# A change to a kernel

A Trainium2 kernel in raw Bass. Each change is traced through the code before it is run; then its result is given, and at the end why.

## The inputs

From the reference program:

~~~python
D_MODEL = 1024
BATCH = 1
SEQ = 256
DEPTH = 2
N_MIXERS = 4
D_FF = 2816
NORM_EPS = 1e-6
ROPE_THETA = 500000.0
ROPE_FRACTION = 4
BLOCK = 128
NEG_INF = -1e30
SWA_HEADS = 16
SWA_KV_HEADS = 2
SWA_HEAD_DIM = 64
SWA_WINDOW = 128
GDN_HEADS = 8
GDN_HEAD_DIM = 128
GDN_CONV = 4
GDN_CHUNK = 64
SSD_D_INNER = 2 * D_MODEL
SSD_HEAD_DIM = 64
SSD_HEADS = SSD_D_INNER // SSD_HEAD_DIM
SSD_GROUPS = 4
SSD_STATE = 128
SSD_CONV = 4
SSD_CHUNK = 128
DIL_PATTERN = ((128, 1), (512, 4), (2048, 16))
DIL_HEADS = 16
DIL_KV_HEADS = 4
DIL_HEAD_DIM = 64
kernel_name = "hybrid_interleaved_swa_gdn_ssd_dilated"
~~~

The reference program's inputs, by name, type and shape:

~~~text
x: float32 [1, 256, 1024]
positions: int32 [1, 256]
l0_norms: float32 [6, 1024]
l0_ffn_w_in: float32 [2, 1024, 5632]
l0_ffn_w_out: float32 [2, 2816, 1024]
a_w_in: float32 [1024, 1280]
a_b_in: float32 [1280]
a_sinks: float32 [16]
a_w_out: float32 [1024, 1024]
l1_norms: float32 [6, 1024]
l1_ffn_w_in: float32 [2, 1024, 5632]
l1_ffn_w_out: float32 [2, 2816, 1024]
b_w_in: float32 [1024, 4112]
b_conv_w: float32 [4, 3072]
b_A_log: float32 [8]
b_dt_bias: float32 [8]
b_norm: float32 [128]
b_w_out: float32 [1024, 1024]
l2_norms: float32 [6, 1024]
l2_ffn_w_in: float32 [2, 1024, 5632]
l2_ffn_w_out: float32 [2, 2816, 1024]
c_w_in: float32 [1024, 5152]
c_conv_w: float32 [4, 3072]
c_conv_b: float32 [3072]
c_dt_bias: float32 [32]
c_A_log: float32 [32]
c_D: float32 [32]
c_norm: float32 [2048]
c_w_out: float32 [2048, 1024]
l3_norms: float32 [6, 1024]
l3_ffn_w_in: float32 [2, 1024, 5632]
l3_ffn_w_out: float32 [2, 2816, 1024]
d_w_in: float32 [1024, 4608]
d_w_out: float32 [1024, 1024]
~~~

## The kernel

This version passes the check below. Parts that the changes do not touch are left out, as marked.

~~~python
from contextlib import ExitStack
import numpy as np
import concourse.bass as bass
from concourse import mybir
F32 = mybir.dt.float32
F32R = mybir.dt.float32r
I32 = mybir.dt.int32
ALU = mybir.AluOpType
ACT = mybir.ActivationFunctionType
AX = mybir.AxisListType
P = 128
D = 1024
KT = D // P
TT = 2
S = TT * P
# ... lines 16 to 22 left out
UNIT = 2048
NH, KVH, DH = 16, 2, 64
# ... lines 25 to 31 left out
GH, GD = 8, 128
HG = 4
NG = GH // HG
TAPS = 4
KBANK = [3, 3, 4, 5]
DBANK = [3, 0, 4, 5]
# ... lines 38 to 48 stand in the diff
UBASE = [sum(UNITS[s] for s in STAGES[:n]) for n in range(len(STAGES) + 1)]
TBASE = [sum(INPUTS[s] for s in STAGES[:n]) for n in range(len(STAGES) + 1)]
OUT_INPUTS = [TBASE[n] + 1 for n, s in enumerate(STAGES) if s != "ffn"]
FFN_OF = {n: i for i, n in enumerate(n for n, s in enumerate(STAGES) if s == "ffn")}
COEF = [0.5, 1.0, 0.5, 0.5, 1.0, 0.5]
CHUNKS = {1: (1024, "k"), 2: (1536, "k"), 3: (0, "q"), 4: (512, "q"), 5: (2048, "v"), 6: (2560, "v"),
# ... lines 55 to 58 left out
def build(nc, x, positions, l0_norms, l0_ffn_w_in, l0_ffn_w_out, a_w_in, a_b_in, a_sinks, a_w_out,
# ... lines 60 to 63 left out
    with ExitStack() as ctx:
        def sb(name, shape, dt=F32):
            return ctx.enter_context(nc.sbuf_tensor(name, shape, dt))
        def sem(name):
            return ctx.enter_context(nc.semaphore(name))
# ... lines 69 to 82 left out
        ident = sb("ident", [P, P])
# ... lines 84 to 95 left out
        nm = sb("minus_rowmax", [P, TT, NH])
        rl = sb("row_sums", [P, TT, NH])
# ... lines 98 to 104 stand in the diff
        dinv = sb("diag_inverse", [P, B * B])
        dprod = sb("diag_product", [P, 64])
        cw = sb("conv_w", [P, TAPS * CT])
        alog = sb("a_log", [P, GH])
        dtb = sb("dt_bias", [P, GH])
        small = sb("gdn_small", [P, 20, TT, GH])
        PS = ctx.enter_context(nc.psum_tensor("banks", [P, 8, 512], F32))
# ... lines 112 to 138 left out
        Wm = view(6144, 2 * GH, P)
        Tm = view(8192, 2 * GH, P)
        khT = view(10240, GH, S)
        zs = view(12288, TT, D)
        stage = view(14336, TT, 512)
# ... lines 144 to 149 stand in the diff
        a1v = [view(9216 + 512 * hg, 512) for hg in range(NG)]
        ov = [khat[:, 0, :], vb[:, 0, :]]
        osqv = [khat[:, 1, :], view(11264, D)]
        lasth, lastl = xh[:, KT - 2:KT, :], xl[:, KT - 2:KT, :]
        baT = cacc[0:2 * GH, 0, :]
        Nm = xg[:, :, :].rearrange("p t d -> p (t d)").rearrange("p (b n) -> p b n", b=4)
# ... lines 156 to 175 left out
        dve_own, pool_own = sem("dve_own"), sem("pool_own")
# ... lines 177 to 188 left out
        tap_done, conv_step, conv_done, chan_done = (
# ... lines 190 to 192 left out
        qss_done, rq_done, v_done, z_done, kd_done = (
            sem("q_sumsq"), sem("q_scale"), sem("v_beta"), sem("z_silu"), sem("k_decayed"))
# ... lines 195 to 205 stand in the diff
        oss_done, ro_done = sem("o_sumsq"), sem("o_scale")
        def own(eng, s):
            n = [0]
            def link(ins, wait=True):
                n[0] += 1
                ins.then_inc(s, 1)
                if wait:
                    eng.wait_ge(s, n[0])
                return n[0]
# ... lines 215 to 225 left out
            return 4 + t if c == 1 else 2 + t if c == 2 else (2 * (c - 3) + t) % 3
        def bc(ap, n):
# ... lines 228 to 233 stand in the diff
        @block.sync
        def _(sp):
# ... lines 236 to 297 left out
        def _(pool):
# ... lines 299 to 302 left out
            def select(v, op, fill, base, pattern, mult):
                link(pool.affine_select(out=v, in_=v, compare_op=op, fill=fill, base=base, pattern=pattern,
                                        channel_multiplier=mult))
# ... lines 306 to 311 left out
            for c0 in (0, 256):
                select(smask[:, c0:c0 + P], ALU.is_ge, NEG, 0, [[-1, P]], 1)
            select(smask[:, P:2 * P], ALU.is_gt, NEG, 0, [[1, P]], -1)
            link(pool.memset(cumU[:], 1.0))
            select(cumU[:], ALU.is_ge, 0.0, 0, [[1, P]], -1)
# ... lines 317 to 328 stand in the diff
            for i in range(HALF):
                last = pool.memset(es[:, 0, i:i + 1], float(freq[i]))
# ... lines 331 to 362 left out
            def parity():
# ... lines 364 to 375 left out
                pool.tensor_scalar(even[:], even[:], -1.0, None, ALU.mult).then_inc(consts, 1)
# ... lines 377 to 421 left out
            def gdn():
# ... lines 423 to 439 left out
                def decays():
                    pool.wait_ge(gc_done, 2)
                    pool.tensor_tensor(sm[10], sm[10], sm[9], ALU.subtract).then_inc(gdl, 1)
                def k_scale(c):
                    hs = slice((c - 1) * HG, c * HG)
                    pool.wait_ge(kss_done, 2 * c)
                    for t in range(TT):
                        power(small[:, 15, t, hs], small[:, 14, t, hs], 1.0, EPS, HG).then_inc(rk_done, 1)
                        pool.wait_ge(rk_done, 2 * (c - 1) + t + 1)
                def q_squares(c):
                    for i in range(4):
                        pool.wait_ge(chan_done, 4 * (c - 1) + i + 1)
# ... lines 452 to 460 left out
                def g_mask(b):
                    hg, t = divmod(b, 2)
                    pool.tensor_tensor(Tm[:, 4 * b:4 * b + 4, :], rows(lowS[:], HG),
                                       bc(small[:, 8, t, hg * HG:hg * HG + HG], P), ALU.mult).then_inc(gm_done, 1)
                def cut_decay(b):
                    pool.wait_ge(n_done, b + 1)
                    v = PTm[:, b, :].rearrange("p (h f) -> p h f", h=HG)
                    pool.affine_select(out=v, in_=v, compare_op=ALU.is_ge, fill=0.0, base=0,
                                       pattern=[[0, HG], [1, P]], channel_multiplier=-1).then_inc(d_cut, 1)
# ... lines 470 to 475 left out
                pool.memset(Wm, 0.0).then_inc(wt0_zero, 1)
                pool.wait_ge(d_ps, 4)
                pool.memset(Tm, 0.0).then_inc(wt0_zero, 1)
# ... lines 479 to 485 left out
                q_squares(4)
                q_scale(3)
# ... lines 488 to 504 stand in the diff
                    hs = slice(hg * HG, hg * HG + HG)
# ... lines 506 to 508 left out
                    link(power(r, r, 1.0 / GD, EPS, HG))
# ... lines 510 to 532 left out
        def _(act):
# ... lines 534 to 537 left out
            def hi(u, c, n=UNIT):
                if isinstance(u, int) and u >= total:
                    return
                third = (u - c % 3) // 3 if isinstance(u, int) else None
                act.wait_ge(raw_in[c % 3], 32 * (third + 1))
                if u >= SLOTS:
                    act.wait_ge(w_used, u - SLOTS + 1)
                act.activation(whi[:, c % 3, 0:n], raw[:, c % 3, 0:n], ACT.Copy).then_inc(w_hi, 1)
            def hi_half(u, c, k):
# ... lines 547 to 550 left out
                act.activation(whi[:, c % 3, at], raw[:, c % 3, at], ACT.Copy).then_inc(w_hi if k else half_hi, 1)
            def hi_loop(base, j, c):
                act.wait_ge(raw_in[c % 3], j * 32 + 32 * (base // 3 + c // 3 + 1))
                act.wait_ge(w_used, j * 3 + (base + c - SLOTS + 1))
                act.activation(whi[:, c % 3, :], raw[:, c % 3, :], ACT.Copy).then_inc(w_hi, 1)
# ... lines 556 to 564 left out
            def turned(ti, m):
                t, h = order(ti, m)
                act.wait_ge(xT_ps, 4 * ti + m + 1)
                if ti in TBASE:
# ... lines 569 to 571 left out
                    for k in range(4):
                        col = 2 * KT * n + 4 * h + k
# ... lines 574 to 577 left out
                scale = gcol[:, COLS - 1:COLS] if ti == OUT_INPUTS[1] else 1.0
                act.activation(xh[:, 4 * h:4 * h + 4, t * P:(t + 1) * P], heads(PS[:, 6 + h, :]),
                               ACT.Copy, scale=scale).then_inc(xT_hi, 1)
            def square_y(n, t):
                tile_done(act, t, y_ready, n + 1, UBASE[n + 1])
                act.wait_ge(xsq[t], n + 1)
                for h in range(2):
                    act.activation(junk[:, t, h * 512:h * 512 + 512], PS[:, 2 * t + h, :], ACT.Square,
                                   scale=1.0 / (32 * COEF[n]), accum_out=yss[:, t, h:h + 1]).then_inc(ysq, 1)
            def first_piece(k):
# ... lines 588 to 592 left out
                act.activation(whi[:, 0, at], raw[:, 0, at], ACT.Copy).then_inc(first_hi if k < 3 else w_hi, 1)
            def second_piece(i):
# ... lines 595 to 599 left out
                act.activation(whi[:, 1, at], raw[:, 1, at], ACT.Copy).then_inc(w_hi if i else second_hi, 1)
# ... lines 601 to 631 left out
            def ffn(n):
                f, base = FFN_OF[n], UBASE[n]
                def silu(j, banks=HBANK):
                    for t in range(TT):
# ... lines 636 to 641 left out
                        act.activation(sg[:, t, :], PS[:, banks[t], 0:FC], ACT.Silu,
                                       scale=rstd[:, t:t + 1]).then_inc(silu_done, 1)
# ... lines 644 to 667 left out
            def swa(n):
# ... lines 669 to 673 left out
                def turn(e):
                    act.wait_ge(sT_ps, e + 1)
                    if e == 0:
                        act.activation(kT.rearrange("p k s -> p (k s)"), PS[:, 6, :], ACT.Copy).then_inc(sT_done, 1)
                    else:
                        act.activation(qT[:, 2 * e - 2:2 * e, :].rearrange("p k s -> p (k s)"),
                                       PS[:, QBANK[e], :], ACT.Copy).then_inc(sT_done, 1)
# ... lines 681 to 708 left out
            def gdn(n):
# ... lines 710 to 714 left out
                def turn_k(e):
                    hg, t = divmod(e, 2)
                    act.wait_ge(kT_ps, e + 1)
                    act.activation(khT[:, hg * HG:hg * HG + HG, t * P:(t + 1) * P], heads(PS[:, KBANK[e], :]),
                                   ACT.Copy).then_inc(kT_done, 1)
                def rows_of(c, t):
# ... lines 721 to 723 left out
                    act.activation(stage[:, t, :], PS[:, chunk_bank(c, t), :], ACT.Copy,
                                   scale=rstd[:, t:t + 1]).then_inc(ch_evac, 1)
                def z_of(c, t):
                    tile_done(act, t, ch_ready, c, base + 2 * c + 1)
                    act.activation(zs[:, t, (c - 7) * 512:(c - 6) * 512], PS[:, chunk_bank(c, t), :],
                                   ACT.Silu, scale=rstd[:, t:t + 1]).then_inc(z_done, 1)
                def first_tap(c):
                    for i in range(4):
                        act.wait_ge(fT_ready, 2 * (c - 1) + i // 2 + 1)
                        if c > 1:
                            act.wait_ge(chan_done, 4 * (c - 2) + i + 1)
                        tile = CHUNKS[c][0] // P + i
                        act.activation(cacc[:, i, :], PS[:, 6 + i // 2, (i % 2) * S:(i % 2 + 1) * S], ACT.Copy,
                                       scale=cw[:, 3 * CT + tile:3 * CT + tile + 1]).then_inc(tap_done, 1)
# ... lines 738 to 743 left out
                def channels(c):
                    kind, hg = CHUNKS[c][1], (CHUNKS[c][0] % D) // 512
                    for i in range(4):
# ... lines 747 to 750 left out
                        act.activation(dst, cacc[:, i, :], ACT.Silu).then_inc(chan_done, 1)
                def pack(b):
                    act.wait_ge(n_done, b + 1)
                    nm = heads(Nm[:, b, :])
                    for q in range(4):
                        at = slice(32 * q, 32 * q + 32)
# ... lines 757 to 771 stand in the diff
                        act.wait_ge(bT_ready, 2 * (c - 1) + t + 1)
                        act.activation(vb[:, t, hg * 512:hg * 512 + 512], PS[:, 4 + t, :], ACT.Copy).then_inc(v_done, 1)
# ... lines 774 to 779 stand in the diff
                        (rows_of if c <= 6 else z_of)(c, 0)
# ... lines 781 to 810 left out
                        channels(5)
# ... lines 812 to 824 stand in the diff
                        act.activation(f(4), f(0), ACT.Exp, scale=-1.0).then_inc(gate_exp, 1)
# ... lines 826 to 832 left out
                    if s in (4, 6):
# ... lines 834 to 853 stand in the diff
                def sumsq(t, hg, v):
                    for i in range(HG):
                        h = hg * HG + i
# ... lines 857 to 876 left out
        def _(pe):
# ... lines 878 to 1031 left out
            def swa(n):
                base, ti = UBASE[n], TBASE[n]
                vcol = QC + P
                def turn_q(e):
                    for i in range(2):
                        for t in range(TT):
                            pair = 2 * e - 2 + i
# ... lines 1039 to 1104 left out
                pe.transpose(PS[:, 3, 0:TAPS * CT], cwr[0:TAPS * CT, :],
                             ident[0:TAPS * CT, 0:TAPS * CT]).then_inc(cw_ps, 1)
# ... lines 1107 to 1136 left out
            def gdn(n):
                base, ti = UBASE[n], TBASE[n]
                g_flat = small[:, 8, :, :].rearrange("p t h -> p (t h)")
                def col(i):
                    return slice(i * P, (i + 1) * P)
                def four(bank, lhs, rhs, start=True):
                    for i in range(HG):
                        last = pe.matmul(PS[:, bank, col(i)], lhs(i), rhs(i), start=start, stop=True)
                    return last
# ... lines 1146 to 1155 left out
                def turn_back(c):
                    pe.wait_ge(chan_done, 4 * c)
                    free = {1: (ch_evac, 2), 2: (kh_done, 2), 3: (n_done, 1), 4: (n_done, 3), 5: (qss_done, 2),
                            6: (v_done, 2)}[c]
                    pe.wait_ge(*free)
                    if c == 5:
                        pe.wait_ge(n_done, 4)
                    if CHUNKS[c][1] == "q":
                        pe.wait_ge(qsq_done, 4 * (c - 2))
                        for t in range(TT):
                            for i in range(4):
                                last = pe.matmul(PS[:, c, 4 * t + i:4 * t + i + 1], rT[:, i, t * P:(t + 1) * P],
                                                 ones[:, 0:1], start=True, stop=True)
                            last.then_inc(bT_ready, 1)
                    else:
                        for t in range(TT):
                            for i in range(4):
                                last = pe.transpose(PS[:, 4 + t, col(i)], rT[:, i, t * P:(t + 1) * P], ident[:])
                            last.then_inc(bT_ready, 1)
# ... lines 1175 to 1183 left out
                def decay(b):
# ... lines 1185 to 1187 left out
                    four(DBANK[b], lambda i: Tm[:, 4 * b + i, :], lambda i: cumU[:]).then_inc(d_ps, 1)
# ... lines 1189 to 1195 left out
                def kq(b):
                    hg, t = divmod(b, 2)
                    tok = slice(t * P, (t + 1) * P)
                    pe.wait_ge(*{0: (qss_done, 1), 1: (conv_done, 24), 2: (conv_done, 24), 3: (p_done, 1)}[b])
# ... lines 1200 to 1205 stand in the diff
                pe.wait_ge(w_lo, base + 2)
                pe.wait_ge(xT_lo, 4 * ti + 2)
# ... lines 1208 to 1222 left out
                for s in range(3, PROJ_UNITS):
# ... lines 1224 to 1229 left out
                    if h == 0 and c == 6:
                        pe.wait_ge(n_done, 2)
# ... lines 1232 to 1250 left out
                        kk(3)
                    if s == 11:
# ... lines 1253 to 1260 stand in the diff
                        pe.wait_ge(z_done, 1)
                    wide(s, 1, PS[:, chunk_bank(c, 1), :], 512, 4, 4 * h, h == 0, h == 1).then_inc(w_used, 1)
                    if s == 3:
                        pe.wait_ge(ba_cols, 1)
                        for t in range(TT):
                            last = pe.transpose(PS[:, 1, t * n2:(t + 1) * n2], baT[:, t * P:(t + 1) * P],
                                                ident[0:n2, 0:n2])
                        last.then_inc(ba_ps, 1)
                    if s % 2 and 1 <= (s - 1) // 2 <= 6:
# ... lines 1270 to 1275 stand in the diff
                        turn_back(4)
                    if s == 9:
                        kk(0)
# ... lines 1279 to 1342 stand in the diff
                pe.wait_ge(kd_done, 1)
                for hg in range(NG):
                    pe.wait_ge(c3["vn0"], hg + 1)
# ... lines 1346 to 1351 stand in the diff
                    four(6 + hg, lambda i: khT[:, hg * HG + i, P:S], lambda i: NM[:, hg, col(i)]).then_inc(c3["zp"], 1)
                for hg in range(NG):
                    four(hg, lambda i: gqT[:, hg * HG + i, P:S], lambda i: NM[:, hg, col(i)]).then_inc(c3["ap"], 1)
# ... lines 1355 to 1360 stand in the diff
                    pe.wait_ge(c3["vn1"], hg + 1)
                    four(4 + hg, lambda i: PTm[:, 2 * hg + 1, col(i)], lambda i: vn1v[hg][:, col(i)]
# ... lines 1363 to 1371 left out
        def _(dve):
            link = own(dve, dve_own)
            def lo(u, c):
                if isinstance(u, int) and u >= total:
                    return
                dve.wait_ge(w_hi, u + 1)
                dve.tensor_tensor(wlo[:, c % 3, :], raw[:, c % 3, :], whi[:, c % 3, :], ALU.subtract).then_inc(w_lo, 1)
            def lo_half(u, c, k):
                dve.wait_ge(w_hi, u + 1)
                at = slice(k * UNIT // 2, (k + 1) * UNIT // 2)
                ins = dve.tensor_tensor(wlo[:, c % 3, at], raw[:, c % 3, at], whi[:, c % 3, at], ALU.subtract)
                if k:
                    ins.then_inc(w_lo, 1)
            def turned(ti, m):
                t, h = order(ti, m)
                dve.wait_ge(xT_hi, 4 * ti + m + 1)
                if ti in TBASE:
                    n = TBASE.index(ti)
                    for k in range(4):
                        col = 2 * KT * n + 4 * h + k
# ... lines 1392 to 1398 left out
                if ti == OUT_INPUTS[1]:
                    dve.scalar_tensor_tensor(out=xl[at], in0=heads(PS[:, 6 + h, :]), scalar=gcol[:, COLS - 1:COLS],
                                             in1=xh[at], op0=ALU.mult, op1=ALU.subtract).then_inc(xT_lo, 1)
                    return
                dve.tensor_tensor(xl[at], heads(PS[:, 6 + h, :]), xh[at], ALU.subtract).then_inc(xT_lo, 1)
# ... lines 1404 to 1497 left out
            def swa(n):
                base = UBASE[n]
                scale = -DH ** -0.5
                def masked(h):
                    dve.wait_ge(s_ready, h + 1)
                    if h >= 2:
                        dve.wait_ge(p_ready, h - 1)
                    for t, cols in enumerate((slice(0, P), slice(P, 384))):
                        dve.tensor_tensor_reduce(out=sc[:, h % 2, cols], in0=PS[:, h % 2, cols],
                                                 in1=smask[:, cols], scale=scale, scalar=nsink[:, h:h + 1],
                                                 op0=ALU.add, op1=ALU.min,
                                                 accum_out=nm[:, t, h:h + 1]).then_inc(s_masked, 1)
# ... lines 1510 to 1557 left out
            def gdn(n):
# ... lines 1559 to 1581 left out
                def conv(c):
                    for pair in range(2):
                        at = {}
                        for k in range(1, TAPS):
                            for i in (2 * pair, 2 * pair + 1):
                                if k == 1:
                                    dve.wait_ge(tap_done, 4 * (c - 1) + 2 * pair + 2)
                                else:
                                    dve.wait_ge(dve_own, at[i])
                                col = (TAPS - 1 - k) * CT + CHUNKS[c][0] // P + i
# ... lines 1592 to 1599 left out
                def n_of(b):
# ... lines 1601 to 1608 left out
                    last.then_inc(n_done, 1)
                def p_of(b):
                    dve.wait_ge(d_cut, b + 1)
                    dve.wait_ge(kq_ps, b + 1)
                    dve.tensor_tensor(PTm[:, b, :], PS[:, QKBANK[b], :], PTm[:, b, :], ALU.mult
                                      ).then_inc(p_done, 1)
                def by_block(k):
                    return diag[:, k, :].rearrange("p (m h i) -> p i m h", m=2 * GH, h=2)
                def by_matrix(k):
                    return diag[:, k, :].rearrange("p (i m h) -> p i m h", i=B, m=2 * GH)
                x = dinv[:].rearrange("p (i r) -> p i r", i=B)
                def diagonal():
                    dve.wait_ge(packed, 4)
                    link(dve.transpose(by_matrix(1), by_block(0)))
                    v = diag[:, 1, :].rearrange("p (i h r) -> p i h r", i=B, h=2)
                    dve.wait_ge(consts, 1)
# ... lines 1625 to 1627 left out
                def solve(j0, j1):
                    if j0 == 1:
                        dve.memset(dinv[:, 0:B * B:B + 1], 1.0)
                    for j in range(j0, j1):
                        n = B - 1 - j
                        d = dprod[:, 0:n * j].rearrange("p (i r) -> p i r", i=n)
                        link(dve.tensor_tensor(d, x[:, j:j + 1, 0:j].to_broadcast([P, n, j]),
                                               x[:, j + 1:B, j:j + 1].to_broadcast([P, n, j]), ALU.mult))
                        link(dve.tensor_tensor(x[:, j + 1:B, 0:j], x[:, j + 1:B, 0:j], d, ALU.add))
                def spread():
# ... lines 1638 to 1650 stand in the diff
                    if s == 2:
                        dve.wait_ge(w_used, base + 3)
                        dve.tensor_copy(baT, PS[0:2 * GH, 0, 0:S]).then_inc(ba_cols, 1)
# ... lines 1654 to 1678 left out
                    if s == 12:
                        lo(base + 15, 15)
                    if s == 13:
                        conv(6)
                        lo(base + 16, 16)
# ... lines 1684 to 1693 stand in the diff
                        dve.wait_ge(ba_ps, 1)
                        for t in range(TT):
                            at = t * 2 * GH
                            dve.tensor_scalar(small[:, 0, t, :], PS[:, 1, at:at + GH], rstd[:, t:t + 1], None,
                                              ALU.mult)
                            dve.tensor_scalar(small[:, 1, t, :], PS[:, 1, at + GH:at + 2 * GH], rstd[:, t:t + 1],
# ... lines 1700 to 1702 left out
                    if s in (3, 5, 7):
# ... lines 1704 to 1724 stand in the diff
                def output(t, hg):
                    hs, cols = part_of(hg)
                    dve.wait_ge(ro_done, 2 * t + hg + 1)
                    dve.tensor_tensor(heads(xg[:, t, cols]), heads(ov[t][:, cols]), bc(small[:, 19, t, hs], GD),
                                      ALU.mult).then_inc(xg_ready, 1)
                def new_values(t, hg, bank, dst, p_, done):
                    hs, cols = part_of(hg)
                    dve.wait_ge(c3[p_], hg + 1)
                    dve.tensor_tensor(heads(dst), heads(PS[:, bank + hg, :]), bc(small[:, 12, t, hs], GD), ALU.mult
# ... lines 1734 to 1739 stand in the diff
                    dve.wait_ge(oss_done, hg + 1)
                    dve.tensor_tensor(khat[:, 0, cols], PS[:, 2 + hg, :], zs[:, 0, cols], ALU.mult
                                      ).then_inc(c3["o0"], 1)
                for hg in range(NG):
# ... lines 1744 to 1767 left out
                dve.wait_ge(gated1, NG)
# ... lines 1769 to 1801 left out
~~~

## The check

Each version is built for the chip and then run in the instruction-level simulator with its race detector on. The run must end, and the outputs must be finite and agree with the reference within bounds. A version can fail by a data race, a semaphore race, a deadlock, NaN or inf, wrong values, a read of memory that it has not written, or a refusal by the build. The simulator fills memory that was never written with NaN and refuses most reads of bytes that still belong to an earlier tile.

## Change 1, to the kernel above

~~~diff
--- before.py
+++ after.py
@@ -38,11 +38,11 @@
 NBANK = [3, 0, 4, 5]
 QKBANK = [3, 6, 7, 3]
 CT = 3 * GH
-LEVELS = (16, 32)
-NLEV = len(LEVELS) + 1
 B = 16
 COLS = 12 * KT + 1
 TOP, LOW = slice(0, 64), slice(64, 128)
+STRIPS = [slice(32 * q, 32 * q + 32) for q in range(4)]
+PAIRS = ((STRIPS[0], STRIPS[1]), (STRIPS[2], STRIPS[3]))
 STAGES = ["ffn", "swa", "ffn", "ffn", "gdn", "ffn"]
 UNITS = {"ffn": 3 * STEPS, "swa": 9, "gdn": 21}
 INPUTS = {"ffn": 1, "swa": 2, "gdn": 2}
@@ -98,7 +98,7 @@
         es = sb("exp_sink", [P, TT, NH])
         cumU = sb("upper_ones", [P, P])
         lowS = sb("lower_ones", [P, P])
-        lvl = sb("level_masks", [P, NLEV - 1, P])
+        lvl = sb("level_mask", [P, P])
         even = sb("even_rows", [P, 2])
         bmask = sb("block_mask", [P, B, 2, B])
         diag = sb("diag_blocks", [P, 3, 2 * B * B])
@@ -144,6 +144,8 @@
         Dm = view(14336, 2, 512)
         cacc = view(15360, 4, S)
         NM = view(15360, 2, 512)
+        Wp = diag[:, 1, :].rearrange("p (m c) -> p m c", m=2 * GH)
+        Tp = diag[:, 2, :].rearrange("p (m c) -> p m c", m=2 * GH)
         rT = view(16384, 4, S)
         R1 = view(16384, 2, 512)
         vn1v = [view(8192 + 512 * hg, 512) for hg in range(NG)]
@@ -195,11 +197,12 @@
         kT_ps, kT_done = sem("kT_psum"), sem("kT_done")
         gm_done, d_ps, d_exp, d_cut = sem("g_masked"), sem("decay_psum"), sem("decay_exp"), sem("decay_cut")
         kk_ps, n_done, kq_ps, p_done = sem("kk_psum"), sem("n_done"), sem("kq_psum"), sem("p_done")
-        consts, packed, unpacked, wt0_zero, wt0_done = (
-            sem("gdn_consts"), sem("diag_packed"), sem("diag_turned_back"), sem("wt_zeroed"), sem("wt_init"))
-        nm_ready = sem("masked_n")
-        y_ps, y_cp, wt_ps, wt_done = sem("y_psum"), sem("y_copied"), sem("wt_psum"), sem("wt_updated")
-        w_ps, w_cp = sem("w_turned_psum"), sem("w_turned")
+        consts, packed, unpacked, wt0_zero = (
+            sem("gdn_consts"), sem("diag_packed"), sem("diag_turned_back"), sem("wt_zeroed"))
+        n16_ready = sem("n_masked_in_place")
+        y_ps, y_cp, prod_ps, t_done = sem("y_psum"), sem("y_copied"), sem("products_psum"), sem("tw_updated")
+        w32_done, t_spread, w_spread = (
+            sem("w32_quarters"), sem("t_unpacked"), [sem(f"w_unpacked{t}") for t in range(TT)])
         c3 = {k: sem("c3_" + k) for k in ("vn0p", "vn0", "o0p", "o0", "s1p", "s1", "zp", "r1", "ap", "a1",
                                          "vn1p", "vn1", "bp", "o1")}
         gated1 = sem("o_gated1")
@@ -228,6 +231,10 @@
             return ap.unsqueeze(2).to_broadcast([P, ap.shape[1], n])
         def rows(ap, n):
             return ap.unsqueeze(1).to_broadcast([P, n, ap.shape[1]])
+        def of_tile(m, t):
+            return m.rearrange("p (g t i) c -> p t g i c", g=NG, t=TT)[:, t, :, :, :]
+        def by_matrix4(ap):
+            return ap.rearrange("p (g i c) -> p g i c", g=NG, i=HG)
         def heads(ap, n=HG):
             return ap.rearrange("p (h d) -> p h d", h=n)
         block = ctx.enter_context(nc.Block())
@@ -317,12 +324,10 @@
             link(pool.memset(lowS[:], 1.0))
             select(lowS[:], ALU.is_gt, 0.0, 0, [[-1, P]], 1)
             link(pool.memset(lvl[:], 0.0))
-            for i, b in enumerate(LEVELS):
-                nb = P // (2 * b)
-                v = lvl[:, i, :].rearrange("p (B h r) -> p B h r", h=2, r=b)[:, :, 1, :]
-                link(pool.memset(v, 1.0))
-                select(v, ALU.is_ge, 0.0, 0, [[-2 * b, nb], [0, b]], 1)
-                select(v, ALU.is_ge, 0.0, b - 1, [[2 * b, nb], [0, b]], -1)
+            v = lvl[:].rearrange("p (B h r) -> p B h r", h=2, r=B)[:, :, 1, :]
+            link(pool.memset(v, 1.0))
+            select(v, ALU.is_ge, 0.0, 0, [[-2 * B, P // (2 * B)], [0, B]], 1)
+            select(v, ALU.is_ge, 0.0, B - 1, [[2 * B, P // (2 * B)], [0, B]], -1)
             link(pool.memset(bmask[:], 1.0))
             select(bmask[:], ALU.is_ge, 0.0, 0, [[1, B], [0, 2], [-1, B]], 0)
             freq = (500000.0 ** (-np.arange(0, ROT, 2, dtype=np.float32) / ROT)).astype(np.float32)
@@ -488,17 +493,20 @@
                 cut_decay(2)
                 cut_decay(3)
                 q_scale(4)
-                def masked(q):
-                    level, b = divmod(q, 4)
-                    if q == 0:
-                        pool.wait_ge(chan_done, 24)
-                        pool.wait_ge(n_done, 4)
-                    elif q >= 2:
-                        pool.wait_ge(y_ps, q - 1)
-                    pool.tensor_tensor(heads(NM[:, q % 2, :]), heads(Nm[:, b, :]), rows(lvl[:, level, :], HG),
-                                       ALU.mult).then_inc(nm_ready, 1)
-                for q in range(4 * len(LEVELS)):
-                    masked(q)
+                pool.wait_ge(packed, 4)
+                for at in STRIPS:
+                    v = Nm[at].rearrange("p b (i c) -> p (b i) c", i=HG)[:, :, at]
+                    pool.tensor_tensor(v, v, lvl[at, at].unsqueeze(1).to_broadcast([32, 2 * GH, 32]), ALU.mult
+                                       ).then_inc(n16_ready, 1)
+                for t in range(TT):
+                    pool.wait_ge(t_done, t + 1)
+                    for at in STRIPS[0:2]:
+                        last = pool.tensor_copy(of_tile(Tm[at, :, at], t), of_tile(Tp[at], t))
+                    last.then_inc(t_spread, 1)
+                for pair in (STRIPS[2:4], STRIPS[0:2]):
+                    for at in pair:
+                        last = pool.tensor_copy(of_tile(Wm[at, :, at], 1), of_tile(Wp[at], 1))
+                    last.then_inc(w_spread[1], 1)
                 link(pool.tensor_tensor(sm[14], sm[17], sm[17], ALU.mult))
                 for m in range(2 * NG):
                     t, hg = divmod(m, NG)
@@ -757,15 +765,6 @@
                         last = act.activation(diag[at, 0, 128 * b:128 * b + 128].rearrange("p (m c) -> p m c", m=HG),
                                               nm[at, :, at], ACT.Copy)
                     last.then_inc(packed, 1)
-                def unpack():
-                    act.wait_ge(wt0_zero, 2)
-                    for k, m in enumerate((Wm, Tm)):
-                        act.wait_ge(unpacked, k + 1)
-                        for q in range(4):
-                            at = slice(32 * q, 32 * q + 32)
-                            last = act.activation(m[at, :, at],
-                                                  diag[at, 1 + k, :].rearrange("p (m c) -> p m c", m=2 * GH), ACT.Copy)
-                        last.then_inc(wt0_done, 1)
                 def v_rows(c):
                     hg = (CHUNKS[c][0] % D) // 512
                     for t in range(TT):
@@ -774,6 +773,15 @@
                 def decay(b):
                     act.wait_ge(d_ps, b + 1)
                     act.activation(PTm[:, b, :], PS[:, DBANK[b], :], ACT.Exp).then_inc(d_exp, 1)
+                def y_copy(level):
+                    rows_, at = [(slice(0, P), slice(0, 256)), (slice(0, P), slice(256, 512)),
+                                 (LOW, slice(0, 512))][level]
+                    n_ = at.stop - at.start
+                    for t in range(TT):
+                        act.wait_ge(y_ps, 2 * level + t + 1)
+                        if level == 2:
+                            act.wait_ge(prod_ps, 2 + t + 1)
+                        act.activation(Dm[rows_, t, at], PS[rows_, 4 + t, 0:n_], ACT.Copy).then_inc(y_cp, 1)
                 for s in range(1, PROJ_UNITS):
                     c = s // 2
                     if s % 2 == 0:
@@ -812,13 +820,14 @@
                     if s == 14:
                         channels(6)
                     if s == 16:
+                        y_copy(0)
+                        z_of(c, 1)
+                        break
+                    hi(base + s + 3, s + 3)
+                    if s == 15:
                         v_rows(6)
-                        z_of(c, 1)
-                    hi(base + s + 3, s + 3)
-                    if s % 2 == 0 and s not in (10, 12, 16):
+                    if s % 2 == 0 and s not in (10, 12):
                         (rows_of if c <= 6 else z_of)(c, 1)
-                    if s == 15:
-                        unpack()
                     if s == 4:
                         act.wait_ge(gate_arg, 1)
                         act.activation(f(3), f(2), ACT.Exp).then_inc(gate_exp, 1)
@@ -834,20 +843,23 @@
                         channels(c - 1)
                     if s == 11:
                         first_tap(c)
-                nq = 4 * NLEV
-                for q in range(nq):
-                    act.wait_ge(y_ps, q + 1)
-                    if q >= 2:
-                        act.wait_ge(wt_ps, q - 1)
-                    if q < nq - 4:
-                        act.activation(Dm[:, q % 2, :], PS[:, q % 2, :], ACT.Copy).then_inc(y_cp, 1)
-                    else:
-                        act.activation(Dm[LOW, q % 2, 0:256], PS[LOW, q % 2, 0:256], ACT.Copy).then_inc(y_cp, 1)
-                    if 2 <= q < nq - 2:
-                        b = (q - 2) % 4
-                        act.wait_ge(w_ps, q - 1)
-                        act.activation(Wm[:, 4 * b:4 * b + 4, :], heads(PS[:, 2 + q % 2, :]), ACT.Copy
-                                       ).then_inc(w_cp, 1)
+                act.wait_ge(t_done, 1)
+                act.wait_ge(wt0_zero, 2)
+                for at in STRIPS[2:4]:
+                    last = act.activation(of_tile(Wm[at, :, at], 0), of_tile(Wp[at], 0), ACT.Copy)
+                last.then_inc(w_spread[0], 1)
+                y_copy(1)
+                for t in range(TT):
+                    act.wait_ge(prod_ps, 2 + t + 1)
+                    for up_, down_ in PAIRS:
+                        last = act.activation(of_tile(Wm[up_, :, down_], t), by_matrix4(PS[up_, t, 0:256]),
+                                              ACT.Copy, scale=-1.0)
+                    last.then_inc(w32_done, 1)
+                y_copy(2)
+                for at in STRIPS[0:2]:
+                    last = act.activation(of_tile(Wm[at, :, at], 0), of_tile(Wp[at], 0), ACT.Copy)
+                last.then_inc(w_spread[0], 1)
+                hi(base + 19, 19)
                 for hg in range(NG):
                     act.wait_ge(c3["s1p"], hg + 1)
                     act.activation(NM[:, hg, :], PS[:, 4 + hg, :], ACT.Copy).then_inc(c3["s1"], 1)
@@ -1200,6 +1212,18 @@
                     pe.wait_ge(chan_done, 16)
                     four(QKBANK[b], lambda i: khT[:, hg * HG + i, tok], lambda i: gqT[:, hg * HG + i, tok]
                          ).then_inc(kq_ps, 1)
+                def matrices(t):
+                    return [(g * HG + i, 2 * g + t, i) for g in range(NG) for i in range(HG)]
+                def y16():
+                    pe.wait_ge(unpacked, 1)
+                    pe.wait_ge(n16_ready, 4)
+                    pe.wait_ge(v_done, 4)
+                    for t in range(TT):
+                        for j, b, i in matrices(t):
+                            for at in STRIPS:
+                                last = pe.matmul(PS[at, 4 + t, 32 * j:32 * j + 32], heads(Nm[:, b, :])[at, i, at],
+                                                 Tp[at, 4 * b + i, :], start=True, stop=True)
+                        last.then_inc(y_ps, 1)
                 n2 = 2 * GH
                 begin(n)
                 wide(0, 0, PS[:, 4, :], 512, 4, 0, True, False)
@@ -1253,8 +1277,10 @@
                         turn_back(3)
                     if s == 14:
                         kq(0)
+                    if s == 15:
+                        turn_back(6)
                     if s == 16:
-                        turn_back(6)
+                        y16()
                     if h == 0 and 4 <= c <= 7:
                         pe.wait_ge(ch_evac, 2 * c - 3)
                     if h == 0 and c == 8:
@@ -1270,6 +1296,9 @@
                         turn_chunk((s - 1) // 2)
                     if s in (5, 7, 13):
                         turn_back((s - 3) // 2)
+                    if s == 15:
+                        kq(1)
+                        kq(2)
                     if s == 8:
                         turn_k(1)
                     if s == 12:
@@ -1279,64 +1308,54 @@
                         kk(1)
                         decay(2)
                         decay(3)
-                for b in range(1, 4):
-                    kq(b)
-                nq = 4 * NLEV
-                for q in range(nq + 1):
-                    if q < nq:
-                        b = q % 4
-                        if q < nq - 4:
-                            pe.wait_ge(nm_ready, q + 1)
-                        if q == 0:
-                            pe.wait_ge(wt0_done, 2)
-                        if q < 2:
-                            pe.wait_ge(z_done, q + 2)
-                        if q >= 4:
-                            pe.wait_ge(wt_done, q - 3)
-                        if q >= 2:
-                            pe.wait_ge(y_cp, q - 1)
-                        if q < nq - 4:
-                            last = four(q % 2, lambda i: NM[:, q % 2, col(i)], lambda i: Tm[:, 4 * b + i, :])
-                        else:
-                            for i in range(HG):
-                                last = pe.matmul(PS[LOW, q % 2, i * 64:i * 64 + 64],
-                                                 Nm[TOP, b, i * P + 64:i * P + P], Tm[TOP, 4 * b + i, TOP],
-                                                 start=True, stop=True)
-                        last.then_inc(y_ps, 1)
-                    if q >= 1:
-                        r = q - 1
-                        b = r % 4
-                        pe.wait_ge(y_cp, r + 1)
-                        if r >= 2:
-                            pe.wait_ge(wt_done, r - 1)
-                        if r >= nq - 4:
-                            if r < nq - 2:
-                                pe.wait_ge(w_cp, r - 1)
-                            for i in range(HG):
-                                last = pe.matmul(PS[TOP, 2 + r % 2, i * 64:i * 64 + 64],
-                                                 Dm[LOW, r % 2, i * 64:i * 64 + 64], Wm[LOW, 4 * b + i, LOW],
-                                                 start=True, stop=True)
-                        else:
-                            if r < 2:
-                                pe.wait_ge(v_done, r + 3)
-                            if r >= 4:
-                                pe.wait_ge(w_cp, r - 3)
-                            last = four(4 + r % 2, lambda i: Wm[:, 4 * b + i, :], lambda i: Dm[:, r % 2, col(i)])
-                        last.then_inc(wt_ps, 1)
-                    if 2 <= q < nq - 2:
-                        r = q - 2
-                        b = r % 4
-                        pe.wait_ge(wt_done, r + 1)
-                        if r == 0:
-                            pe.wait_ge(z_done, 4)
-                        if r == 1:
-                            pe.wait_ge(p_done, 4)
-                        if r >= 2:
-                            pe.wait_ge(w_cp, r - 1)
-                        for i in range(HG):
-                            last = pe.transpose(PS[:, 2 + r % 2, col(i)], Tm[:, 4 * b + i, :], ident[:])
-                        last.then_inc(w_ps, 1)
-                pe.wait_ge(wt_done, nq)
+                for t in range(TT):
+                    pe.wait_ge(y_cp, t + 1)
+                    pe.wait_ge(unpacked, 2)
+                    pe.wait_ge(p_done, 3)
+                    for j, b, i in matrices(t):
+                        for at in STRIPS:
+                            y = Dm[at, t, 32 * j:32 * j + 32]
+                            pe.matmul(PS[at, 6 + t, 32 * j:32 * j + 32], Wp[at, 4 * b + i, :], y,
+                                      start=True, stop=True)
+                            last = pe.matmul(PS[at, 6 + t, 256 + 32 * j:288 + 32 * j], y, Wp[at, 4 * b + i, :],
+                                             start=True, stop=True)
+                    last.then_inc(prod_ps, 1)
+                kq(3)
+                for t in range(TT):
+                    pe.wait_ge(t_done, t + 1)
+                    for j, b, i in matrices(t):
+                        for up_, down_ in PAIRS:
+                            last = pe.matmul(PS[down_, 4 + t, 32 * j:32 * j + 32],
+                                             heads(Nm[:, b, :])[up_, i, down_], Tp[up_, 4 * b + i, :],
+                                             start=True, stop=True)
+                    last.then_inc(y_ps, 1)
+                pe.wait_ge(z_done, 3)
+                for t in range(TT):
+                    pe.wait_ge(y_cp, 2 + t + 1)
+                    for j, b, i in matrices(t):
+                        for p_, (up_, down_) in enumerate(PAIRS):
+                            y, w = Dm[down_, t, 256 + 32 * j:288 + 32 * j], Wp[down_, 4 * b + i, :]
+                            if p_ == 0:
+                                pe.matmul(PS[down_, 6 + t, 32 * j:32 * j + 32], w, y, start=True, stop=True)
+                            last = pe.matmul(PS[up_, t, 32 * j:32 * j + 32], y, w, start=True, stop=True)
+                    last.then_inc(prod_ps, 1)
+                for t in range(TT):
+                    pe.wait_ge(t_done, 2 + t + 1)
+                    pe.wait_ge(t_spread, t + 1)
+                    for j, b, i in matrices(t):
+                        last = pe.matmul(PS[LOW, 4 + t, 64 * j:64 * j + 64], Nm[TOP, b, i * P + 64:i * P + P],
+                                         Tm[TOP, 4 * b + i, TOP], start=True, stop=True)
+                    last.then_inc(y_ps, 1)
+                for t in range(TT):
+                    pe.wait_ge(y_cp, 4 + t + 1)
+                    pe.wait_ge(w_spread[t], 1)
+                    pe.wait_ge(w32_done, t + 1)
+                    for j, b, i in matrices(t):
+                        last = pe.matmul(PS[TOP, 6 + t, 64 * j:64 * j + 64], Dm[LOW, t, 64 * j:64 * j + 64],
+                                         Wm[LOW, 4 * b + i, LOW], start=True, stop=True)
+                    last.then_inc(prod_ps, 1)
+                pe.wait_ge(t_done, 5)
+                pe.wait_ge(w_spread[0], 2)
                 for hg in range(NG):
                     four(hg, lambda i: Wm[:, 8 * hg + i, :], lambda i: vb[:, 0, (hg * HG + i) * P:(hg * HG + i + 1) * P]
                          ).then_inc(c3["vn0p"], 1)
@@ -1346,6 +1365,7 @@
                     four(4 + hg, lambda i: khat[:, 1, (hg * HG + i) * P:(hg * HG + i + 1) * P],
                          lambda i: Dm[:, hg, col(i)]).then_inc(c3["s1p"], 1)
                 for hg in range(NG):
+                    pe.wait_ge(*((p_done, 4) if hg else (z_done, 4)))
                     four(2 + hg, lambda i: PTm[:, 2 * hg, col(i)], lambda i: Dm[:, hg, col(i)]).then_inc(c3["o0p"], 1)
                 for hg in range(NG):
                     pe.wait_ge(c3["s1"], hg + 1)
@@ -1355,6 +1375,9 @@
                 for hg in range(NG):
                     pe.wait_ge(c3["r1"], hg + 1)
                     pe.wait_ge(c3["o0"], hg + 1)
+                    if hg == 0:
+                        pe.wait_ge(t_done, 6)
+                        pe.wait_ge(w_spread[1], 2)
                     four(2 + hg, lambda i: Wm[:, 8 * hg + 4 + i, :], lambda i: R1[:, hg, col(i)]
                          ).then_inc(c3["vn1p"], 1)
                 for hg in range(NG):
@@ -1638,13 +1661,13 @@
                     shape = [P, B, 2, B]
                     xt = x.rearrange("p i r -> p r i")
                     mt = bmask[:].rearrange("p i h r -> p r h i")
+                    link(dve.tensor_tensor(diag[:, 0, :].rearrange("p (r h i) -> p r h i", r=B, h=2),
+                                           xt.unsqueeze(2).to_broadcast(shape), mt, ALU.mult))
+                    dve.transpose(by_block(2), by_matrix(0)).then_inc(unpacked, 1)
+                    dve.wait_ge(unpacked, 1)
                     link(dve.tensor_tensor(diag[:, 0, :].rearrange("p (i h r) -> p i h r", i=B, h=2),
                                            x.unsqueeze(2).to_broadcast(shape), bmask[:], ALU.mult))
                     dve.transpose(by_block(1), by_matrix(0)).then_inc(unpacked, 1)
-                    dve.wait_ge(unpacked, 1)
-                    link(dve.tensor_tensor(diag[:, 0, :].rearrange("p (r h i) -> p r h i", r=B, h=2),
-                                           xt.unsqueeze(2).to_broadcast(shape), mt, ALU.mult))
-                    dve.transpose(by_block(2), by_matrix(0)).then_inc(unpacked, 1)
                 dve.wait_ge(rstd_ready, n + 1)
                 lo(base + 3, 3)
                 for s in range(1, PROJ_UNITS):
@@ -1684,10 +1707,10 @@
                         solve(8, B - 1)
                         spread()
                     if s == 15:
-                        p_of(0)
-                        lo(base + 17, 17)
+                        for b in range(3):
+                            p_of(b)
                     if s == 16:
-                        lo(base + 18, 18)
+                        lo_half(base + 17, 17, 0)
                     if s <= 8:
                         lo(base + s + 3, s + 3)
                     if s == 3:
@@ -1704,21 +1727,24 @@
                         conv(s // 2)
                     if s == 5:
                         k_rows(1)
-                for b in range(1, 4):
-                    p_of(b)
-                nq = 4 * NLEV
-                for r in range(nq):
-                    b = r % 4
-                    dve.wait_ge(wt_ps, r + 1)
-                    if r < nq - 4:
-                        v = Tm[:, 4 * b:4 * b + 4, :]
-                        dve.tensor_tensor(v, v, heads(PS[:, 4 + r % 2, :]), ALU.subtract).then_inc(wt_done, 1)
-                        if r < 2:
-                            lo_half(base + 19, 19, r)
-                    else:
-                        dve.tensor_scalar(Wm[TOP, 4 * b:4 * b + 4, LOW],
-                                          PS[TOP, 2 + r % 2, 0:256].rearrange("p (h d) -> p h d", h=HG), -1.0, None,
-                                          ALU.mult).then_inc(wt_done, 1)
+                for t in range(TT):
+                    dve.wait_ge(prod_ps, t + 1)
+                    for k, m in enumerate((Tp, Wp)):
+                        v = of_tile(m, t)
+                        last = dve.tensor_tensor(v, v, by_matrix4(PS[:, 6 + t, 256 * k:256 * k + 256]), ALU.subtract)
+                    last.then_inc(t_done, 1)
+                for t in range(TT):
+                    dve.wait_ge(prod_ps, 2 + t + 1)
+                    dve.wait_ge(wt0_zero, 2)
+                    dve.tensor_scalar(of_tile(Tm[STRIPS[1], :, STRIPS[0]], t),
+                                      by_matrix4(PS[STRIPS[1], 6 + t, 0:256]), -1.0, None, ALU.mult
+                                      ).then_inc(t_done, 1)
+                p_of(3)
+                lo_half(base + 17, 17, 1)
+                for t in range(TT):
+                    dve.wait_ge(prod_ps, 4 + t + 1)
+                    dve.tensor_scalar(of_tile(Wm[TOP, :, LOW], t), by_matrix4(PS[TOP, 6 + t, :]), -1.0, None, ALU.mult
+                                      ).then_inc(t_done, 1)
                 dve.wait_ge(eg_done, 1)
                 def part_of(hg):
                     return slice(hg * HG, hg * HG + HG), slice(hg * 512, hg * 512 + 512)
@@ -1734,6 +1760,8 @@
                                       ).then_inc(c3[done], 1)
                 for hg in range(NG):
                     new_values(0, hg, 0, Dm[:, hg, :], "vn0p", "vn0")
+                lo(base + 18, 18)
+                lo(base + 19, 19)
                 for hg in range(NG):
                     hs, cols = part_of(hg)
                     dve.wait_ge(c3["o0p"], hg + 1)
~~~

### Trace

1. Hunks in order.
- Constants: LEVELS and NLEV go; STRIPS (four 32-partition slices) and PAIRS arrive.
- `lvl` shrinks to [P, P].
- `Wp` = diag[:,1,:] and `Tp` = diag[:,2,:], each [P,16,32].
- Semaphores: wt0_done, nm_ready, wt_ps, wt_done, w_ps, w_cp go; n16_ready, prod_ps, t_done, w32_done, t_spread, w_spread[2] arrive.
- Helpers `of_tile` ([p,2,4,c]) and `by_matrix4`.
- Pool builds one level mask, masks the diagonal 32-blocks of Nm in place, copies Tp to Tm and Wp to Wm (tile 1).
- ACT: `unpack` goes; `y_copy` (banks 4/5 to Dm); break at s=16; v_rows(6) at s=15; Wm spreads; hi(base+19) moved late.
- PE: `y16` (banks 4/5), turn_back(6), kq(1), kq(2) at s=15; three product levels in banks 4-7 and 0/1; new waits in the tail.
- DVE: spread order swapped; p_of(0..2) at s=15; new subtract/negate steps; lo(17) split, lo(18), lo(19) moved late.

2. Counts. y_ps: y16 gives 1,2; level 1 gives 3,4; level 2 gives 5,6. `y_copy` waits `2 * level + t + 1`: 1,2 / 3,4 / 5,6, and y_cp follows the same numbers. prod_ps gives 1..6 from PE only. t_done gives 1..6 from DVE only. `unpacked` 1 now means Tp and 2 means Wp; y16 reads Tp after `unpacked, 1`, and level 0 reads Wp after `unpacked, 2`. The numbers agree.

3. w_spread. w_spread[0] has only ACT increments: 1 for strips 2,3 and 2 for strips 0,1. PE needs LOW after 1 and the whole Wm tile 0 after `w_spread[0], 2`. w_spread[1] has only Pool increments, in the same order, with `w_spread[1], 2` before the tile-1 vn1p matmul. Each semaphore has a single producer.

4. In-place mask of Nm. Pool waits `packed, 4`, so ACT's pack reads are over, and pack waits n_done up to 4. Pool writes [at,16,at]; lvl[at,at] starts on the same partitions. y16 waits `n16_ready, 4`. Levels 1 and 2 read off-diagonal blocks (up_/down_, TOP×64:128) that the mask leaves alone. DVE later writes xg, which Nm views, only after the c3 chain from PE.

5. Pool spreads. Tm diagonal strips 0,1 are written after `t_done, t+1`. Pool's own memset of Tm is earlier on the same partitions, and level 0 is far downstream; Tm[TOP,:,TOP] also gets [S1,S0] from DVE after `wt0_zero, 2`, and block [S0,S1] keeps the zero. PE reads after `t_done, 2+t+1` and `t_spread, t+1`. Pool's Wm tile-1 copies follow its wait on t_done 2, which sits on the last DVE instruction (the Wp update). Wp is only read afterwards.

6. Dm = view(14336,2,512) is the same range as `stage`. y_copy(0) writes it at s=16, after y_ps 1. That needs v_done 4, which follows bT_ready for turn_back(6), chan_done 24 and the turn_chunk(6) reads of stage on PE. The chain orders the overwrite. Level 0 writes columns 0:256, level 1 256:512. Level 2 overwrites LOW 0:512 after `prod_ps, 2+t+1`, which covers the PE reads of both earlier levels for that tile.

7. Banks 4/5. turn_back(6) waits `v_done, 2`. y16 waits `v_done, 4`. Level 1 writes bank 4+t after t_done t+1, which follows prod_ps t+1 and y_cp t+1. Level 2 writes after t_done 3+t, which follows prod_ps 3+t and y_cp 3+t. s1p writes bank 4+hg after PE has waited y_cp 5 and 6. Every reuse has a wait behind it.

8. Banks 6/7. kq(1), kq(2) write 6 and 7 after `conv_done, 24`. Level 0 waits `p_done, 3` before overwriting them. Level 1 writes bank 6+t after PE waited t_done 1 and 2. Level 2 writes PS[TOP,6+t] after t_done 3,4. zp writes bank 6+hg after vn0, which DVE issues after t_done 6. All groups use start=True with stop=True on disjoint columns, so cleared bits do no harm.

9. Banks 0/1/2/3. chunk_bank(7) is (8+t)%3 = 2, 0; chunk_bank(8) is (10+t)%3 = 1, 2. z_done 2 frees bank 0 and 3 frees bank 1; level 1 waits `z_done, 3`. ACT reads banks 0/1 and increments w32_done; PE waits w32_done 1,2 before vn0p reuses them. o0p on bank 2 waits `z_done, 4`, on bank 3 `p_done, 4`. kq(3) waits p_done 1 for bank 3.

10. Does ACT still run z_of(7,1)? At s=14 the condition `s % 2 == 0 and s not in (10, 12)` still runs it before the break at 16. z_done reaches 4 through y_copy(0), then z_of(8,1). ACT's y_copy(0) at s=16 needs y16, issued by PE before `wide(16,1)`; y16 needs v_done 4, which ACT gives at s=15 after hi(base+18). hi(base+18) needs w_used base+18-SLOTS+1; with three slots that is base+16, given by wide(15,1), which PE issues after turn_back(6), which needs chan_done 24 from s=14. No cycle appears there.

11. Weights. PE s=16 needs w_lo base+17, given by lo(base+16) at DVE s=13. lo(17) completes after p_of(3); hi(base+19) needs w_used base+17 from wide(16,1). lo(18), lo(19) follow new_values, and units 17 onward are used only by the output projection. DVE p_of(1), p_of(2) at s=15 need kq_ps 2,3, from PE at the end of s=15, which need conv_done 24 (DVE s=13). spread precedes them, so `unpacked` is reached. The increments stay in order 17, 18, 19.

12. Level-1 row tiles. For p_=0 PE writes PS[S1,6+t] and PS[S0,t], for p_=1 PS[S2,t]. Operands sit at down_ partitions 32 and 96. Bank t receives writes from row tiles 32 and 96, in quadrants 0 and 2. The Trainium skill, "PSUM — Partial Sum Buffer", measured collisions for different row tiles in one bank × quadrant, and clean runs for different quadrants. These quadrants differ; y16 and level 0 likewise pair strip q with quadrant q.

13. Row tiles across phases. Bank 6 quadrant 1: level 0 uses row tile 32, level 1 also 32; level 2 writes TOP from row 64 after semaphore waits. Operand start partitions 0/32/64/96 are the ones the Trainium skill, "TensorE: Matmul & The Clock Gate", allows.

14. Values. The old update was T -= W^T·(N^T·T), W = T^T. Level 0 gives Wp^T·y for Tp and y^T·Wp for Wp, the transpose; k=0 reads columns 0:256, k=1 256:512. Index j = 4g+i matches `by_matrix4`, and matrix 4b+i = 8g+4t+i matches `of_tile`. Level 1: y = N[up,down]^T·T[up], T[down,up] = −W[down]^T·y, W[up,down] = −y^T·W[down]. Only T[S1,S0] is needed for Tm TOP. Wm ends with diagonals, [S0,S1], [S2,S3] and [TOP,LOW], the rest zero.

15. Weighing. No fault follows from the printed lines. The riskiest new access is y_copy(2) overwriting Dm LOW, closed by `act.wait_ge(prod_ps, 2 + t + 1)`, next the Dm/stage overlap closed through `v_done, 4`. Residual risk lies in the left-out ACT and PE lines and the same-bank strip matmuls. The forecast is a pass.

Verdict before the run: it passes the check (chance of passing: 66 in 100).

### Result

The version failed with a data race.

~~~text
RaceCondition: Serialization hazard (Pool instruction with Q7 core 0 reading SBUF partitions 32-47 then Pool instruction with Q7 core 2 reading SBUF partitions 32-47): the earlier instruction is Pool instruction #214 and engine Pool is only synchronized with Pool instructions through #206 when the current instruction issues; two Q7 cores both reading, or both writing, the same 16 SBUF partitions at the same time can corrupt data and hang the Pool engine (seen on trn2 hardware). Make the Pool engine wait for the earlier instruction's completion before it issues the current one.
Earlier instruction:
I-805 :  PL TensorCopy out=[dt.float32@mixer_arena_set+563744:[[17408, 32], [1024, 2], [128, 4], [1, 32]]] in=[dt.float32@diag_blocks_set+49792:[[1536, 32], [256, 2], [1, 128]]]  update:S[w_unpacked1]++1
Current instruction:
I-806 :  PL TensorTensor out=[dt.float32@gdn_small_set+224:[[320, 128], [1, 16]]] in=[dt.float32@gdn_small_set+272:[[320, 128], [1, 16]], dt.float32@gdn_small_set+272:[[320, 128], [1, 16]]] op=AluOpType.mult  update:S[pool_own]++1
~~~

## Trying a fix

The message pairs Pool #214 (I-805) with I-806. I-805 is the last copy of Wp to Wm, on STRIPS[1]: 32 partitions, incrementing w_unpacked1. Q7 cores are counted from the operand's start partition, so core 0 reads 32-47. I-806 is `link(pool.tensor_tensor(sm[14], sm[17], sm[17], ALU.mult))` over 128 partitions, where core 2 reads 32-47. The change put eight strip copies, #207 to #214, after the four masks ending at #206. The waits on t_done cover only those masks, through n16_ready and PE; no Pool wait covers the copies. The repair must make Pool wait for #214 before the full-height instruction. `w_spread[1]` already reaches 2 on it. One wait after the loop covers every copy; among the strips, each 16 partitions keep the same core, so no wait is needed there.

~~~diff
--- before.py
+++ after.py
@@ -508,4 +508,5 @@
                         last = pool.tensor_copy(of_tile(Wm[at, :, at], 1), of_tile(Wp[at], 1))
                     last.then_inc(w_spread[1], 1)
+                pool.wait_ge(w_spread[1], 2)
                 link(pool.tensor_tensor(sm[14], sm[17], sm[17], ALU.mult))
                 for m in range(2 * NG):
~~~

The wait holds the full-height multiply until Pool's own second increment of `w_spread[1]`, so #207 to #214 are complete. Only Pool increments that semaphore and both increments precede the wait, so neither a cycle nor a changed count arises. The masks already ran past the detector. The remaining risk is a fault that this stop hid in the later product levels, the tail or the moved weight units; their printed waits recount cleanly, so a pass is likelier. Chance of passing: 77 in 100.

The patched version passed the check.

The pass confirms that the missing Pool wait was the only fault the check meets; the patched version was not run on a chip. The patch cures the fault: Pool now holds the `sm[14]` product until its last strip copy completes. It gives up the overlap of that product with the copies still in flight, and keeps all of the change.

## Why change 1 failed

The deciding rule comes from the message: two Q7 cores both reading, or both writing, the same 16 partitions at once. No bytes need be shared. The Trainium skill, "GPSIMD Engine Reference", says consecutive Pool instructions are no barrier between cores.

In the passing kernel the product followed `masked`, which starts at partition 0 and covers all 128 partitions as the product does, so each core kept its own partitions. The message reports corruption and hangs on trn2.

The trace in hindsight. Step 5 is where the trace stopped short. It checked what precedes the copies, "Pool's Wm tile-1 copies follow its wait on t_done 2", and closed with "Wp is only read afterwards". It never visited the next Pool instruction, the `sm[14]` product, printed as context directly under the added lines.

The diff showed the change of shape beside that line, and step 3 had already placed the wait for `w_spread[1], 2` on PE, before the tile-1 vn1p matmul. That marked an unguarded Pool neighbour.

Step 5's "on the same partitions" for the Tm memset does not give order by itself. The order holds by another path: `t_done` 1 follows level 0 and y16, which waits `n16_ready, 4`, and Pool gives that after the memset. Step 15's "No fault follows from the printed lines" is false: the fault follows from the strip copies and the printed product after them.

Step 12 leans on clean runs that were made with two different engines on different quadrants of one bank. For two TensorE writes, the page it cites quotes AWS that different row tiles cannot access the same PSUM bank at the same time. The pass in the simulator does not settle how the strip matmuls behave on a chip.

To carry over. When operands of two Pool instructions start at different partitions, so that different Q7 cores both read, or both write, the same 16 partitions, check that the earlier one is known to be complete before Pool issues the later one. A wait on Pool, either on the earlier one's semaphore or through a chain that follows its completion, or an explicit drain of Pool must show this, even where the two share no bytes.
